# A change to a kernel

A Trainium2 kernel in raw Bass. Each change is traced through the code before it is run; then its result is given, and at the end why.

## The inputs

From the reference program:

~~~python
D_MODEL = 1024
BATCH = 1
SEQ = 512
DEPTH = 1
CTX_LEN = 256
GRID_W = 64
EPS = 1e-6
CHUNK = 128
A_GROUPS = 8
A_WIDTH = 1024
A_GROUP_DIM = A_WIDTH // A_GROUPS
N_HEADS = 16
N_KV_HEADS = 4
HEAD_DIM = 64
B_WIDTH = N_HEADS * HEAD_DIM
KV_WIDTH = N_KV_HEADS * HEAD_DIM
WINDOW = 128
BLOCK = 128
ROPE_BASE = 10000.0
N_EXPERTS = 16
CAPACITY_FACTOR = 2
D_EXPERT = 2048
OFF_U = 0
OFF_VA = OFF_U + A_WIDTH
OFF_Q = OFF_VA + A_WIDTH
OFF_K = OFF_Q + B_WIDTH
OFF_VB = OFF_K + KV_WIDTH
OFF_GATE = OFF_VB + KV_WIDTH
IN_COLS = OFF_GATE + 2 * D_MODEL
N_META = 16
N_DIR = 2
RWKV_HEADS = 8
RWKV_WIDTH = RWKV_HEADS * HEAD_DIM
DECAY_LORA = 64
ICL_LORA = 64
GATE_LORA = 160
LNX_EPS = 64e-5
ATTN_Q_HEADS = 8
ATTN_KV_HEADS = 2
ATTN_GROUP = ATTN_Q_HEADS // ATTN_KV_HEADS
ATTN_Q_WIDTH = ATTN_Q_HEADS * HEAD_DIM
ATTN_KV_WIDTH = ATTN_KV_HEADS * HEAD_DIM
Q_BLOCK = 128
ROPE_THETA = 10000.0
AXIS_DIM = HEAD_DIM // 2
AXIS_FREQS = AXIS_DIM // 2
D_FF = 4 * D_MODEL
NORM_EPS = 1e-6
def setup_inputs(seed=0):
    out = dict(first_inputs(seed))
    for name, value in second_inputs(seed + 1).items():
        if name != "x":
            out[name + "_2"] = value
    for name, value in third_inputs(seed + 2).items():
        if name != "x":
            out[name + "_3"] = value
    return out
def setup_inputs(seed=0):
    import zlib
    import numpy as np
    out = dict(_drawn_inputs(seed))
    spreads = {}
    factors = {'norm1_g': 2.829,
     'b_merge_gate': 8.0,
     'gmlp_ln_g': 4.497,
     'gmlp_ln_b': 8.0,
     'b_spatial': 8.0,
     'attn_sink': 64.0,
     'norm2_g': 3.139,
     'k_norm_g_2': 2.892,
     'pre_norm_3': 8.0,
     'post_norm_3': 8.0,
     'even_conv_b_3': 64.0,
     'ret_gn_3': 200.0,
     'q_a_norm_3': 8.0,
     'kv_a_norm_3': 8.0}
    for name, (base, spread) in spreads.items():
        noise = np.random.default_rng([zlib.crc32(name.encode()), seed]).standard_normal(out[name].shape)
        drawn = base * np.exp(spread * noise) if base else spread * noise
        out[name] = __import__('jax').numpy.asarray(drawn.astype(out[name].dtype))
    for name, factor in factors.items():
        out[name] = (out[name] * factor).astype(out[name].dtype)
    return out
~~~

## The kernel

This version passes the check below. Parts that the changes do not touch are left out, as marked.

~~~python
from contextlib import ExitStack, contextmanager
import numpy as np
import concourse.bass as bass
from concourse import mybir
ALU = mybir.AluOpType
ACT = mybir.ActivationFunctionType
AX = mybir.AxisListType
F32 = mybir.dt.float32
I32 = mybir.dt.int32
P = 128
D = 1024
KC = D // P
# ... lines 13 to 18 left out
BANKS = 8
EXPERTS, CAP, DFF = 16, 64, 2048
EXPERT_TILES = 12
LB = 64
NBLK = 9
# ... lines 24 to 26 left out
    ident = np.eye(P)
# ... lines 28 to 30 left out
    for half, m in ((16, rot16), (32, rot32)):
# ... lines 32 to 53 left out
    before = np.where(a[None] >= a[:, None], 0, neg)
    after = np.where(a[None] <= a[:, None], 0, neg)
# ... lines 56 to 59 left out
    before = [p < f, p > f]
# ... lines 61 to 83 left out
    at, where = 0, {}
# ... lines 85 to 96 left out
        self.sem, self.base, self.sent = sem, 0, 0
    def add(self, by):
        self.sent += by
        return by
# ... lines 101 to 107 left out
        self.engine, self.count = engine, count
# ... lines 109 to 111 left out
class Core:
    def __init__(self, nc, ctx, dram):
# ... lines 114 to 127 left out
        self.psum = ctx.enter_context(nc.psum_tensor("banks", [P, BANKS * 512], F32))
        self.bank = [self.psum[:, 512 * i:512 * i + 512] for i in range(BANKS)]
# ... lines 130 to 144 left out
        self.side = [{k: count(f"side{i}_{k}") for k in ("squared", "summed", "kept", "rooted", "inverse", "spread", "chunk", "shifted", "step")}
                     for i in range(6)]
# ... lines 147 to 158 left out
        self.tiles, self.named, self.issued, self.done = [], {}, 0, 0
# ... lines 160 to 168 left out
        at = self.pcols[name] + i
        return self.param[rows, at:at + 1]
    def use_params(self, which, at=0):
        first = at
# ... lines 173 to 176 left out
    def plan(self, name, w, c0, c1, k0=0, k1=None, wide=SLOT_COLS):
        k1 = w.shape[0] if k1 is None else k1
        groups = []
        for c in range(c0, c1, wide):
            cw = min(wide, c1 - c)
            group = []
            for k in range(k0, k1, KC * P):
                rows = min(KC * P, k1 - k)
                src = w[k:k + rows, c:c + cw].rearrange("(k p) c -> p k c", p=P)
# ... lines 186 to 193 left out
        self.slot, self.turn, self.before, last, turns = [], [], [], {}, [0] * SLOTS
# ... lines 195 to 201 left out
    def issue_weights(self, engine, upto):
        limit = len(self.tiles) if self.weight_limit is None else self.weight_limit
        while self.issued < limit:
            n = self.issued
            src, kc, cw = self.tiles[n]
# ... lines 207 to 224 left out
class DenseStage:
    def __init__(self, core, jobs, banks=range(BANKS), before=(), lanes=(), loads=(), pool_too=False):
        self.pool_too = pool_too
        self.core, self.banks, self.before, self.lanes, self.loads = core, list(banks), before, lanes, loads
        self.ready = {}
        self.emptied = {"act": core.read_act, "dve": core.read_dve}
        self.work, self.units, self.first = [], [], {}
# ... lines 232 to 251 left out
    def after(self, name, i, other, j, by=1):
# ... lines 253 to 255 left out
        sem = self.emptied[unit["by"]]
        engine.wait_ge(sem.sem, sem.at(unit["nth"]))
    def tensor(self, pe):
        core = self.core
        at = 0
        for group, gs in self.work:
            kcs = sum(kc for _, _, kc, _ in group)
            for n, kk0, kc, cw in group:
                core.weight_ready(pe, n)
                w = core.ring_tile(n)
                for i, u in enumerate(gs):
# ... lines 267 to 270 left out
                    for k in range(kc):
# ... lines 272 to 275 left out
                        to = out if g == 1 else out[32 * (k % g):32 * (k % g) + 32]
# ... lines 277 to 284 left out
        core = self.core
# ... lines 286 to 304 left out
        for i, _ in enumerate(main):
# ... lines 306 to 308 left out
        for _, lane in lanes:
# ... lines 310 to 312 left out
        core = self.core
# ... lines 314 to 360 left out
def units_of(x, tokens, read, by="act", post=None, first=0):
# ... lines 362 to 374 left out
class Norm(Side):
    def __init__(self, core, sems, x, kc, tokens, squares, out, gain, n, eps=1e-6, shift=None, square=None, post=None, banks=(0, 2, 6),
                 keep=None, root_at=32):
        self.parted = False
        self.core, self.s, self.x, self.kc, self.tokens, self.squares, self.out = core, core.side[sems], x, kc, tokens, squares, out
        self.gain, self.n, self.eps, self.shift, self.square, self.post = gain, n, eps, shift, square, post
        self.wide = min(4, kc) if kc != 3 else 2
        bank = lambda i: core.psum[:, 512 * i:]
        self.part, self.sums, self.spread = bank(banks[0])[:, 0:tokens], bank(banks[1]), bank(banks[2])[:, 0:tokens]
# ... lines 384 to 386 left out
        sem = self.s["shifted" if self.shift else "chunk"]
# ... lines 388 to 398 left out
        core, s, mm, tokens = self.core, self.s, self.core.nc.tensor.matmul, self.tokens
# ... lines 400 to 411 left out
        for i, (t0, m) in enumerate(token_tiles(tokens)):
# ... lines 413 to 416 left out
        core, s, mm, tokens = self.core, self.s, self.core.nc.tensor.matmul, self.tokens
        if not self.parted:
            pe.wait_ge(s["inverse"].sem, s["inverse"].at(1))
        for i, (t0, m) in enumerate(token_tiles(tokens)):
# ... lines 421 to 425 left out
        core, s, nc, tokens = self.core, self.s, self.core.nc, self.tokens
# ... lines 427 to 436 left out
        ins = root(core, self.root[:, 0:full], self.sums[:, 0:full], self.n, self.eps)
# ... lines 438 to 451 left out
    def dve_sums(self, dve):
        core, s, nc, tokens = self.core, self.s, self.core.nc, self.tokens
        if self.square == "dve":
            for k in range(self.kc):
                self.x_ready(dve, k)
                of = self.x[:, k, 0:tokens]
# ... lines 458 to 461 left out
        ins = nc.vector.reciprocal(self.root[:, 0:full], self.root[:, 0:full])
# ... lines 463 to 484 left out
class TwoNorms(Side):
    def __init__(self, core, sems, x, squares, gain_squared, gain, out, keeps, root, meta=None):
        self.core, self.s, self.x, self.squares, self.gain_squared, self.gain, self.out = core, core.side[sems], x, squares, gain_squared, gain, out
        self.keeps, self.meta = keeps, meta
        self.part, self.sums, self.second = core.bank[0:2], core.bank[2], core.bank[3]
        self.first, self.both, self.spread_meta = core.bank[5], core.bank[7], core.bank[6][:, SEQ - META:SEQ]
# ... lines 491 to 493 left out
    def pe(self, pe):
        core, s, mm = self.core, self.s, self.core.nc.tensor.matmul
        ones, ident, first32 = core.c("common", "ones"), core.c("common", "ident"), core.c("common", "first32")
# ... lines 497 to 515 left out
        for to, r in ((self.both, self.r12), (self.first, self.r1)):
# ... lines 517 to 521 left out
        core, s, nc = self.core, self.s, self.core.nc
# ... lines 523 to 557 left out
class FirstNorm(Side):
    def __init__(self, norms, gain):
        self.norms, self.gain, self.s = norms, gain, norms.core.side[5]
    def dve(self, dve):
        n, s = self.norms, self.norms.s
        for k in range(KC):
            dve.wait_ge(s["spread"].sem, s["spread"].at(2))
            ins = n.core.nc.vector.scalar_tensor_tensor(out=n.x[:, k, :], in0=n.x[:, k, :], scalar=self.gain(k), in1=n.first, op0=ALU.mult, op1=ALU.mult)
# ... lines 566 to 568 left out
class NormAgain(Side):
    def __init__(self, core, sems, x, root, gain, out):
        self.core, self.s, self.x, self.gain, self.out = core, core.side[sems], x, gain, out
# ... lines 572 to 575 left out
    def pe(self, pe):
        core, s, mm, ident = self.core, self.s, self.core.nc.tensor.matmul, self.core.c("common", "ident")
# ... lines 578 to 589 left out
class HeadNorm(Side):
    def __init__(self, core, sems, x, chunks, tokens, squares, keep, sel, pick, per, n, eps, gain, out, banks, root, first=None,
                 after=None, scale=None, floor=None):
        self.after, self.scale, self.floor = after, scale, floor
        self.core, self.s, self.x, self.chunks, self.tokens, self.squares, self.keep = core, core.side[sems], x, chunks, tokens, squares, keep
        self.sel, self.pick, self.per, self.n, self.eps, self.gain, self.out, self.root = sel, pick, per, n, eps, gain, out, root
        self.groups = [range(c, min(c + 4, chunks)) for c in range(0, chunks, 4)]
        bank = lambda i: core.psum[:, 512 * i:]
        self.part, self.sums, self.spread = bank(banks[0])[:, 0:tokens], bank(banks[1]), [bank(b)[:, 0:tokens] for b in banks[2:]]
        self.first = first
        tiles = token_tiles(tokens)
        self.col = lambda t, c: (t * chunks + c) * per
    def pe(self, pe):
        core, s, mm, tokens, per = self.core, self.s, self.core.nc.tensor.matmul, self.tokens, self.per
        for i, cs in enumerate(self.groups):
# ... lines 605 to 622 left out
        nb, ident = len(self.spread), core.c("common", "ident")
# ... lines 624 to 636 left out
        core, s, nc, tokens = self.core, self.s, self.core.nc, self.tokens
        for i, cs in enumerate(self.groups):
# ... lines 639 to 651 left out
        ins = root(core, self.root[:, 0:self.col(full, 0)], self.sums[:, 0:self.col(full, 0)], self.n, self.eps)
# ... lines 653 to 659 left out
        core, s, nc, tokens = self.core, self.s, self.core.nc, self.tokens
        for _ in self.groups:
# ... lines 662 to 673 left out
        for at in roots:
# ... lines 675 to 687 left out
        self.core, self.s, self.x, self.chunks, self.tokens, self.sel, self.n = core, core.side[sems], x, chunks, tokens, sel, n
        self.sums = [core.psum[:, 512 * b:512 * b + tokens] for b in banks]
    def pe(self, pe):
        core, s = self.core, self.s
# ... lines 692 to 710 left out
    def __init__(self, core, sems, x, chunks, tokens, rot, cos, sin, banks, tmp, first=None):
        self.core, self.s, self.x, self.chunks, self.tokens = core, core.side[sems], x, chunks, tokens
        self.rot, self.cos, self.sin, self.first = rot, cos, sin, first
# ... lines 714 to 716 left out
        core, s = self.core, self.s
# ... lines 718 to 730 left out
        core, s, nc = self.core, self.s, self.core.nc
# ... lines 732 to 745 left out
        for _ in range(self.n):
# ... lines 747 to 750 left out
        self.core, self.s, self.x, self.out, self.chunks, self.tokens, self.first = core, core.side[sems], x, out, chunks, tokens, first
# ... lines 752 to 778 left out
def copy_to(core, dst):
    def read(eng, ps, ch, t0, t1):
        to = dst[0:ps.shape[0], ch, t0:t1]
        if eng == "act":
            return core.nc.scalar.copy(to, ps)
        return core.nc.vector.tensor_copy(to, ps)
# ... lines 785 to 801 left out
def attention(core, pairs, scale, rows, probs, dv, base=0, gate=None, rest=None):
    nc, ident = core.nc, core.c("common", "ident")
# ... lines 804 to 813 left out
    with core.stage() as block:
        @block.tensor
        def _(pe):
            def scores(i):
# ... lines 818 to 821 left out
                for s, count in enumerate(steps):
                    for j in range(count):
                        for h in range(2):
                            products, at, cols = heads[h][0][s]
# ... lines 826 to 828 left out
            def turn(i):
                m, heads = pairs[i][0], pairs[i][1]
                tails = []
                for h in range(2):
# ... lines 833 to 836 left out
                    for b, (_, kp) in enumerate(blocks):
                        lo = heads[h][1] - base + b * P
                        of = row[i % 2][h][0:m, lo:lo + kp]
# ... lines 840 to 858 left out
            def values(i):
# ... lines 860 to 864 left out
                def product(h, b):
                    v, kp = heads[h][4][b]
                    at = 512 * h + b * P if b < 4 else TAIL + P * h
                    to = out[64 * h:64 * h + 64, 0:m] if one_pass else out[:, P * h:P * h + m]
                    return nc.tensor.matmul(to, v, (probs if b < 4 else rest)[i % 2][0:kp, at:at + m], start=b == 0, stop=b == len(heads[h][4]) - 1)
# ... lines 870 to 883 left out
        def _(dve):
# ... lines 885 to 903 left out
            def keep(i):
# ... lines 905 to 907 left out
                of, r = result[:, 0:256], rest[i % 2]
                if one_pass:
                    ins = nc.vector.tensor_tensor(dest, of[:, 0:m], r[:, R:R + m], ALU.mult)
                else:
                    halves = lambda t: t.rearrange("p (h t) -> p h t", h=2)
                    ins = nc.vector.tensor_tensor(dest, halves(of), halves(r[:, R - 256:R]), ALU.mult)
# ... lines 914 to 929 left out
        def _(act):
# ... lines 931 to 945 left out
            def copy_rest(i):
# ... lines 947 to 957 left out
                nc.scalar.copy(rest[i % 2][:, a:b], turned[:, a:b]).then_inc(t_read.sem, t_read.add(1))
# ... lines 959 to 1071 left out
def first_block(core):
    nc, dram = core.nc, core.dram
    X, H, S2, S3, S4, S5, S6 = [s[:, :].rearrange("p (k t) -> p k t", k=KC) for s in core.slab]
    x, h = X[:, :, META:], H[:, :, 0:SEQ]
    flat = [s[:, :] for s in core.slab]
    ident = core.c("common", "ident")
# ... lines 1078 to 1099 left out
    with core.stage() as block:
        @block.sync
        def _(sp):
            for dst, src in pairs:
                sp.dma_start(dst, src).then_inc(core.loaded.sem, core.loaded.add(16))
# ... lines 1105 to 1131 left out
        def _(act):
# ... lines 1133 to 1139 left out
            for i in range(4):
                act.wait_ge(core.weight_used.sem, i + 1)
                nc.scalar.copy(rows_a[:, i, :], core.bank[3 + i][:, :]).then_inc(core.ada["rows"].sem, core.ada["rows"].add(1))
# ... lines 1143 to 1223 left out
    ada = AdaTurn(core, lambda i: rows_b[:, i % 2, :], core.bank[5], at, lambda pe, i: stage.wait_evicted(pe, f"ada{4 + i}", 0), len(stage.units))
# ... lines 1225 to 1270 left out
def expert_choice(core, x, h):
    nc, dram = core.nc, core.dram
    flat = [s[:, :] for s in core.slab]
    ones, ident = core.c("common", "ones"), core.c("common", "ident")
# ... lines 1275 to 1286 left out
    with core.stage() as block:
# ... lines 1288 to 1316 left out
        def _(act):
            for g in range(8):
                act.wait_ge(core.p2a.sem, core.p2a.at(g + 1))
                nc.scalar.copy(htok[:, g // 2, (g % 2) * 512:(g % 2) * 512 + 512], core.bank[1 + g % 4][:, :]).then_inc(core.a2p.sem, core.a2p.add(1))
# ... lines 1321 to 1346 left out
def experts(core, x, htok, rank, aff, iota):
    nc = core.nc
    ident = core.c("common", "ident")
    flat = [s[:, :] for s in core.slab]
# ... lines 1351 to 1360 left out
    G, U, T, Y = core.bank[0:4]
# ... lines 1362 to 1371 left out
    with core.stage() as block:
        @block.sync
        def _(sp):
            for dst, src in ahead_of:
                sp.dma_start(dst, src).then_inc(core.loaded.sem, core.loaded.add(16))
# ... lines 1377 to 1466 left out
        def _(act):
            def fetch(i):
                act.wait_ge(moe["xe_full"].sem, moe["xe_full"].at(2 * i + 1))
                nc.scalar.copy(xe[i % 2][:, 0:4, :].rearrange("p k s -> p (k s)"), XB[0][:, :]).then_inc(moe["xe_act"].sem, moe["xe_act"].add(1))
            def keep_spread(i):
                act.wait_ge(moe["spread_full"].sem, moe["spread_full"].at(i + 1))
                nc.scalar.copy(spread[i % 2], XB[0][:, :]).then_inc(moe["spread_read"].sem, moe["spread_read"].add(1))
# ... lines 1474 to 1526 left out
            def add(i):
                for ch in range(KC):
                    dve.wait_ge(moe["comb_full"].sem, moe["comb_full"].at(KC * i + ch + 1))
                    if i >= 1:
                        dve.wait_ge(moe["added"].sem, moe["added"].at(KC * (i - 1) + ch + 1))
                    nc.vector.scalar_tensor_tensor(out=x[:, ch, :], in0=CB[ch % 2][:, :], scalar=core.mod[:, 40 + ch, 0:1], in1=x[:, ch, :],
                                                   op0=ALU.mult, op1=ALU.add).then_inc(moe["added"].sem, moe["added"].add(1))
# ... lines 1534 to 1593 left out
class Gates(Side):
    def __init__(self, core, sems, z, weights, g, tokens, shifted):
        self.core, self.s, self.z, self.weights, self.g, self.tokens, self.shifted = core, core.side[sems], z, weights, g, tokens, shifted
# ... lines 1597 to 1608 left out
    def act(self, act):
# ... lines 1610 to 1615 left out
        for i, (c, a, b) in enumerate(self.units):
            act.wait_ge(s["summed"].sem, s["summed"].at(i + 1))
            nc.scalar.copy(self.g[:, c, a:b], self.core.bank[6 + i % 2][:, 0:b - a]).then_inc(s["chunk"].sem, s["chunk"].add(1))
# ... lines 1619 to 1622 left out
def second_block(core):
    nc, dram = core.nc, core.dram
    X, H, S2, S3, S4, S5, S6 = [s.rearrange("p (k t) -> p k t", k=KC) for s in core.slab]
    spare = core.ring[SLOTS - 1][:, :, :]
    T = TOK2
# ... lines 1628 to 1670 left out
    flat = lambda t: Carve(t[:, :, :].rearrange("p k c -> p (k c)"))
# ... lines 1672 to 1677 left out
    pieces = [RwkvPiece(core, m, slots[m % 2], S4, S5, S6) for m in range(4)]
# ... lines 1679 to 1792 left out
    def relu_squared(eng, ps, ch, t0, t1):
        to = hidden[:, ch, t0:t1]
        nc.scalar.activation(to, ps, ACT.Relu).then_inc(core.act_step.sem, core.act_step.add(1))
# ... lines 1796 to 1808 left out
class Carve:
    def __init__(self, region):
        self.region, self.at = region, 0
    def __call__(self, n):
        self.at += n
        assert self.at <= self.region.shape[1]
        return self.region[:, self.at - n:self.at]
def in_turn(running):
    while running:
        running = [r for r in running if next(r, "end") != "end"]
# ... lines 1819 to 1830 stand in the diff
        self.AUin, self.VT = units(take(512)), take(P)
        self.BT, self.KT = (take(256).rearrange("p (d c) -> p d c", d=2) for _ in range(2))
        self.BKc = late.rearrange("p (j d t) -> p j d t", j=2, d=2)
        self.RB, self.RK = self.D, self.X
class RwkvSlot:
    def __init__(self, homes):
        sizes = {"AR": 4 * WIDE, "BK": 4 * WIDE, "G": 2 * NBLK * 64, "H": 2 * NBLK * 64, "Rhat": 2 * WIDE, "Vp": WIDE, "PC": 2 * NBLK}
        m = {name: homes[name](size) for name, size in sizes.items()}
        self.AR, self.BK = (m[n].rearrange("p (d j t) -> p d j t", d=2, j=2) for n in ("AR", "BK"))
# ... lines 1840 to 1851 left out
LEVELS = (2, 4, 8, 16, 32)
# ... lines 1853 to 1884 left out
class Factors(Side):
# ... lines 1886 to 1917 left out
    def act(self, act):
# ... lines 1919 to 1940 left out
        nc.scalar.activation(w.BK[:, :, 0, 0:T], w.AR[:, :, 1, 0:T], ACT.Exp, scale=-DECAY_SCALE).then_inc(r["taken"].sem, r["taken"].add(1))
        nc.scalar.activation(w.AR[:, :, 0, 0:T], w.AR[:, :, 0, 0:T], ACT.Exp, scale=DECAY_SCALE)
        act.wait_ge(r["taken"].sem, r["taken"].at(p + 1))
        nc.scalar.activation(w.AR[:, :, 1, 0:T], w.AR[:, :, 1, 0:T], ACT.Exp, scale=DECAY_SCALE).then_inc(r["powers"].sem, r["powers"].add(1))
# ... lines 1945 to 1947 left out
        nc.scalar.copy(w.Vp[:, 0:T], w.v).then_inc(r["values"].sem, r["values"].add(1))
        for _ in range(4):
            yield
    def pool(self, pool):
        w, p, nc, r, T = self.w, self.p, self.core.nc, self.core.rwkv, TOK2
        tt = nc.gpsimd.tensor_tensor
# ... lines 1954 to 1964 left out
        tt(w.AR[:, :, 1, 0:T], w.AR[:, :, 1, 0:T], both_dirs(w.r), ALU.mult).then_inc(r["factors"].sem, r["factors"].add(1))
        for _ in range(4):
            yield
    def dve(self, dve):
        core, w, p, nc, r, T = self.core, self.w, self.p, self.core.nc, self.core.rwkv, TOK2
        tt, icl, t1, t2, goes_on = nc.vector.tensor_tensor, self.icl, self.t1, self.t2, self.goes_on
# ... lines 1971 to 2005 left out
        for s, (a, b) in enumerate(self.halves):
            dve.wait_ge(r["bonus_full"].sem, r["bonus_full"].at(2 * p + s + 1))
            nc.vector.scalar_tensor_tensor(out=w.v[:, a:b], in0=self.bank[:, 0:b - a], scalar=0.5, in1=w.Vp[:, a:b],
                                           op0=ALU.mult, op1=ALU.mult).then_inc(r["bonus_read"].sem, r["bonus_read"].add(1))
            yield
def recurrence(core, pieces, streams, factors, ahead):
    nc, ident, eye64 = core.nc, core.c("common", "ident"), core.c("common", "eye64")
    head = core.c("common", "head")
    T, L, LAST = TOK2, len(LEVELS), NBLK - 1
    halves = splits_of(T)
    masks = lambda n: core.c("second", n).rearrange("p (d t) -> p d t", d=2)
# ... lines 2017 to 2022 stand in the diff
    last_piece = lambda parts: max(p for p, _, _, _ in parts)
    def tokens_of(parts, c):
        for p, t0, n, c0 in parts:
            if c0 <= c < c0 + n:
                return pieces[p], slice(t0 + LB * (c - c0), t0 + LB * (c - c0) + LB)
    scan_bank = core.bank[6]
    r = core.rwkv
    plan = RwkvPlan(len(pieces), len(streams))
    pre_at, scan_at = [], []
# ... lines 2032 to 2050 left out
    with core.stage() as block:
# ... lines 2052 to 2057 left out
        def _(pe):
            mm = nc.tensor.matmul
            def scan(p, w):
                for c in range(1, LAST + 1):
# ... lines 2062 to 2070 left out
                    for n, b in enumerate(outputs_of(c)):
                        before = [(0, b - 1)] * (b > 0) + [(1, b + 1)] * (b < LAST)
                        for i, (d, src) in enumerate(before):
                            for h in range(2):
                                last = mm(scan_bank[half[h], P + LB * n:P + LB * n + LB], w.Hs[half[h], d, src, :],
                                          w.Rhat[half[h], d, b * LB:(b + 1) * LB], start=i == 0, stop=i == len(before) - 1)
                    last.then_inc(r["scan_full"].sem, r["scan_full"].add(1))
                    yield
            def tiles(st, start, jobs):
                yield from idle_until(0, start)
                for i, parts in enumerate(jobs):
# ... lines 2082 to 2102 stand in the diff
                        pe.wait_ge(r["factors"].sem, r["factors"].at(last_piece(parts)))
# ... lines 2104 to 2128 stand in the diff
                            pe.wait_ge(st.masked.sem, st.masked.at((L - 1) * i + l + 1))
# ... lines 2130 to 2148 stand in the diff
                        for c in cs:
                            for h in range(2):
                                to = st.AB[half[h], c, :]
                                A, U = (lambda d: st.AU[half[c], 2 * h + d, 0:64]), (lambda d: st.AU[half[c], 2 * h + d, 64:P])
                                RB, RK = (lambda d: st.RB[half[c], 2 * h + d, :]), (lambda d: st.RK[half[c], 2 * h + d, :])
                                BT, KT, V = (lambda d: st.BT[half[c], d, half[h]]), (lambda d: st.KT[half[c], d, half[h]]), st.VT[half[c], half[h]]
                                at, lhsT, rhs, start, stop = (
                                    (0, A(0), RB(0), True, True), (64, A(1), RB(1), True, True),
                                    (128, U(0), RB(0), True, False), (128, V, RK(0), False, False),
                                    (128, U(1), RB(1), False, False), (128, V, RK(1), False, True),
# ... lines 2159 to 2162 left out
                    last.then_inc(st.to_dve.sem, st.to_dve.add(1))
# ... lines 2164 to 2166 left out
        def _(act):
            def scan(p, w):
                for c in range(1, LAST + 1):
                    yield
            def tiles(st, start, jobs):
                yield from idle_until(0, start)
                for i, parts in enumerate(jobs):
                    W, cs = P, range(2)
                    full = lambda n: act.wait_ge(st.to_act.sem, st.to_act.at(TO_ACT * i + n))
# ... lines 2176 to 2199 stand in the diff
                    if last_piece(parts) >= 2:
                        act.wait_ge(r["states"].sem, r["states"].at(LAST * (last_piece(parts) - 1)))
                    for p, t0, n, c in parts:
                        w, b = pieces[p], t0 // LB
                        if n == 2:
                            nc.scalar.copy(w.Z[:, t0:t0 + P].rearrange("p (c t) -> p c t", c=2), st.AB[:, :, 128:192])
                        else:
                            nc.scalar.copy(w.Z[:, t0:T], st.AB[:, c, 128:128 + T - t0])
                        ins = nc.scalar.copy(w.Hs[:, :, b:b + n, :].rearrange("p d b c -> p b d c"),
# ... lines 2209 to 2213 left out
        def _(pool):
            tt = nc.gpsimd.tensor_tensor
# ... lines 2216 to 2218 left out
            def tiles(st, start, jobs):
                yield from idle_until(0, start)
                for i, parts in enumerate(jobs):
                    W = P
                    yield
                    if last_piece(parts):
                        pool.wait_ge(r["ready"].sem, r["ready"].at(last_piece(parts)))
                    if i >= 1:
                        pool.wait_ge(st.to_act.sem, st.to_act.at(TO_ACT * (i - 1) + 5))
# ... lines 2228 to 2235 left out
                    for l in range(L - 1):
                        pool.wait_ge(st.to_act.sem, st.to_act.at(TO_ACT * i + 2 + l))
# ... lines 2238 to 2245 left out
        def _(dve):
            tt = nc.vector.tensor_tensor
# ... lines 2248 to 2258 left out
            def tiles(st, start, jobs):
                yield from idle_until(0, start)
                for i, parts in enumerate(jobs):
                    W, cs = P, range(2)
                    full = lambda k: dve.wait_ge(st.to_dve.sem, st.to_dve.at(TO_DVE * i + k))
                    x_done = lambda k: dve.wait_ge(st.to_act.sem, st.to_act.at(TO_ACT * i + k))
                    read = lambda ins: ins.then_inc(st.dve_read.sem, st.dve_read.add(1))
                    product = lambda j: st.AB[0:W, :, j * P:(j + 1) * P].rearrange("p h (d t) -> p h d t", d=2)
                    tile_step = Chain(dve, st.dve_step)
                    if i >= 1:
                        dve.wait_ge(st.act_read.sem, st.act_read.at(ACT_READ * i))
# ... lines 2270 to 2276 stand in the diff
                    nc.vector.tensor_copy(by_unit(st.raw)[0:W], product(0))
                    read(tt(by_unit(st.NT)[0:W], product(2), of(strict, W), ALU.mult))
                    yield
# ... lines 2280 to 2287 stand in the diff
                    tt(by_unit(st.RB)[0:W], product(0), of(upto, W), ALU.mult)
                    read(tt(by_unit(st.RK)[0:W], product(1), of(upto, W), ALU.mult))
                    yield
                    full(L + 2)
                    for p, t0, n, c0 in parts:
                        w = pieces[p]
                        by_block = lambda a: a.rearrange("p d (c t) -> p d c t", c=n)
                        tt(by_block(w.Rhat[:, :, t0:t0 + LB * n]), st.AB[:, c0:c0 + n, 0:P].rearrange("p c (d t) -> p d c t", d=2),
                           by_block(w.AR[:, :, 1, t0:t0 + LB * n]), ALU.add)
                        for c in range(c0, c0 + n):
                            b = t0 // LB + c - c0
                            for d in range(2):
                                ins = nc.vector.scalar_tensor_tensor(out=w.G[:, d, b, :], in0=eye64, scalar=w.PC[:, d, b:b + 1],
# ... lines 2301 to 2336 left out
class Angles(Side):
    def __init__(self, core, sems, where, ang, loads):
        self.core, self.s, self.where, self.ang, self.loads = core, core.side[sems], where, ang, loads
# ... lines 2340 to 2350 left out
    def dve(self, dve):
# ... lines 2352 to 2359 left out
        for to, ahead in ((self.sin, 0.0), (self.cos, 0.25)):
# ... lines 2361 to 2374 left out
            nc.vector.tensor_scalar(to, to, 3.1415925, -3.1415925, ALU.min, ALU.max).then_inc(self.s["step"].sem, self.s["step"].add(1))
# ... lines 2376 to 2380 left out
def third_block(core, out):
# ... lines 2382 to 2405 left out
    def silu_after(n):
        def read(eng, ps, ch, t0, t1):
            nc.scalar.wait_ge(conv_done.sem, conv_done.at(n(ch)))
            return nc.scalar.activation(u[:, ch, :], ps, ACT.Silu)
# ... lines 2410 to 2445 left out
    for side, c0 in ((latents[0], 0), (latents[1], 3)):
        side.x_ready = lambda act, k, c0=c0: stage.wait_evicted(act, "latent", c0 + k)
# ... lines 2448 to 2468 left out
    for j in range(4):
        for n in range(4):
            hi, t = (n + 1) * P, slice(n * P, (n + 1) * P)
            heads = []
            for h in range(2):
                rows, hd = slice(64 * h, 64 * h + 64), 2 * j + h
                products = [(qn[:, hd, t], kn[:, hd, 0:hi]), (qr[rows, j, t], kr[rows, 0, 0:hi])]
# ... lines 2476 to 2501 left out
class Retention(Side):
# ... lines 2503 to 2515 left out
    def pe(self, pe):
        core, r, mm, ident = self.core, self.core.ret, self.core.nc.tensor.matmul, self.core.c("common", "ident")
# ... lines 2518 to 2565 left out
    def dve(self, dve):
# ... lines 2567 to 2571 left out
        for n in range(4):
# ... lines 2573 to 2578 left out
            for h in range(2):
                ins = nc.vector.tensor_tensor(self.score[:, h], by4(self.scores[h]), self.intra[:, :, h, :], ALU.mult)
            ins.then_inc(r["scores_read"].sem, r["scores_read"].add(1))
            yield
            if n < 3:
# ... lines 2584 to 2586 left out
                else:
                    dve.wait_ge(r["values_full"].sem, r["values_full"].at(n + 1))
                    for m in range(4):
                        ins = nc.vector.scalar_tensor_tensor(out=self.state[:, m], in0=self.state[:, m], scalar=self.gamma[:, m:m + 1],
# ... lines 2591 to 2661 left out
~~~

## The check

Each version is built for the chip and then run in the instruction-level simulator with its race detector on. The run must end, and the outputs must be finite and agree with the reference within bounds. A version can fail by a data race, a semaphore race, a deadlock, NaN or inf, wrong values, a read of memory that it has not written, or a refusal by the build. The simulator fills memory that was never written with NaN and refuses most reads of bytes that still belong to an earlier tile. The race detector takes semaphore waits and drains, with what follows from them, as order. Queue order serves between TensorE's matmuls and transposes, except in the row-tile case below; on another engine it does not order a compute instruction's write after an earlier compute instruction's read, whatever the distance. It also counts as data races, when nothing orders them, two engines on one PSUM bank and 32-partition quadrant, reads included; two matmuls from different row tiles of one tiling mode into one bank and quadrant; and two Pool instructions in which different Q7 cores both read or both write the same 16 partitions, the cores being counted from each operand's start partition. A wait on an engine's compute instruction covers its earlier compute instructions. Most reads of SBUF or PSUM bytes last written under another tensor's name are refused, padding included.

## Change 1, to the kernel above

~~~diff
--- before.py
+++ after.py
@@ -1819,12 +1819,12 @@
 class RwkvStream:
     def __init__(self, core, i, square, early, late):
         self.AB = core.psum[:, 1024 * i:1024 * i + 1024].rearrange("p (b c) -> p b c", b=2)
-        self.A, self.B = self.AB[:, 0, :], self.AB[:, 1, :]
+        self.flat = core.psum[:, 1024 * i:1024 * i + 1024]
         self.to_act, self.to_dve, self.act_read, self.dve_read, self.dve_step, self.scaled, self.masked = core.tile[i]
         units = lambda t: t.rearrange("p (u t) -> p u t", u=4)
         take = Carve(square)
         self.both = take(512)
-        self.D, self.DT = units(self.both[:, 0:256]), units(self.both[:, 256:512])
+        self.DT, self.D = units(self.both[:, 0:256]), units(self.both[:, 256:512])
         self.X, self.M, self.NT, self.raw = (units(take(256)) for _ in range(4))
         self.AU = units(take(512))
         take = Carve(early)
@@ -2017,6 +2017,8 @@
     strict, upto = masks("strict"), masks("upto")
     level = {b: masks(f"level{b}") for b in (1, 2, 4, 8, 16, 32)}
     half = [slice(0, 64), slice(64, P)]
+    home = lambda u, c: half[c]
+    away = lambda u, c: half[1 - c] if u else half[c]
     by_unit = lambda t: t.rearrange("p (h d) t -> p h d t", h=2)
     of = lambda mask, W: mask[0:W].unsqueeze(1).broadcast_to([W, 2, 2, 64])
     blocks = lambda t: t.rearrange("p (b l) -> p b l", l=LB)
@@ -2082,21 +2084,30 @@
                     W, cs = P, range(2)
                     act_read = lambda n: pe.wait_ge(st.act_read.sem, st.act_read.at(ACT_READ * i + n))
                     dve_read = lambda n: pe.wait_ge(st.dve_read.sem, st.dve_read.at(DVE_READ * i + n))
-                    def products(pairs_of):
-                        for j, (lhsT, rhs) in enumerate(pairs_of):
+                    def products(pairs_of, target=lambda u, c: half[c]):
+                        for j, lhsT, rhs in pairs_of:
                             for d in range(2):
                                 for c in cs:
                                     for h in range(2):
                                         w, tok = tokens_of(parts, c)
                                         side = {"a": w.AR[half[h], d, 0, tok], "r": w.AR[half[h], d, 1, tok],
                                                 "b": w.BK[half[h], d, 0, tok], "k": w.BK[half[h], d, 1, tok]}
-                                        last = mm(st.AB[half[c], h, j * P + d * 64:j * P + d * 64 + 64], side[lhsT], side[rhs], start=True, stop=True)
+                                        last = mm(st.AB[target(2 * h + d, c), h, j * P + d * 64:j * P + d * 64 + 64], side[lhsT], side[rhs],
+                                                  start=True, stop=True)
                         return last
-                    def diagonal(to, lhsT, rhs):
-                        for u in range(4):
+                    def crossing(first, every, n, lhsT, rhs, source, target):
+                        for u in (1, 0, 2, 3):
                             for c in cs:
-                                n = rhs(u)[half[c]].shape[1]
-                                last = mm(to[half[c], u * n:(u + 1) * n], lhsT[half[c], u, :], rhs(u)[half[c]], start=True, stop=True)
+                                last = mm(st.flat[target(u, c), first + every * u:first + every * u + n], lhsT[source(u, c), u, :], rhs[source(u, c), u, :],
+                                          start=True, stop=True)
+                        return last
+                    def both_updates():
+                        for ud, ut in ((1, 0), (2, 1), (3, 2), (0, 3)):
+                            for c in cs:
+                                mm(st.flat[home(ud, c), 448 + 64 * ud:512 + 64 * ud], st.DT[away(ud, c), ud, :], st.X[away(ud, c), ud, :], start=True, stop=True)
+                            for c in cs:
+                                last = mm(st.flat[away(ut, c), 192 + 64 * ut:256 + 64 * ut], st.X[away(ut, c), ut, :], st.DT[away(ut, c), ut, :],
+                                          start=True, stop=True)
                         return last
                     if last_piece(parts):
                         pe.wait_ge(r["ready"].sem, r["ready"].at(last_piece(parts)))
@@ -2104,25 +2115,30 @@
                     if i >= 1:
                         act_read(0)
                         dve_read(0)
-                    last = products((("b", "a"), ("a", "b"), ("k", "a")))
+                    products(((1, "a", "b"), (0, "b", "a"), (2, "k", "a")))
+                    last = products(((3, "b", "a"),), away)
                     last.then_inc(st.to_act.sem, st.to_act.add(1))
                     yield
                     dve_read(1)
-                    for j in range(3):
-                        src = lambda p: (pieces[p].AR[:, 0, 0], pieces[p].AR[:, 1, 0], pieces[p].Vp)[j]
-                        if len(parts) == 1:
-                            p, t0, _, _ = parts[0]
-                            nc.tensor.transpose(st.A[:, j * P:(j + 1) * P], src(p)[:, t0:t0 + P], ident)
-                        else:
-                            for p, t0, _, c in parts:
-                                mm(st.A[half[c], j * P:(j + 1) * P], src(p)[:, t0:t0 + LB], ident, start=True, stop=True)
-                    diagonal(st.B, st.M, lambda u: st.D[:, u, :]).then_inc(st.to_act.sem, st.to_act.add(1))
+                    if len(parts) == 1:
+                        p, t0, _, _ = parts[0]
+                        nc.tensor.transpose(st.flat[:, 2 * P:3 * P], pieces[p].Vp[:, t0:t0 + P], ident)
+                    else:
+                        for p, t0, _, c in parts:
+                            mm(st.flat[half[c], 2 * P:3 * P], pieces[p].Vp[:, t0:t0 + LB], ident, start=True, stop=True)
+                    for d, (a, b), to in ((0, (0, 64), home), (0, (64, P), lambda u, c: away(2, c)), (1, (0, P), lambda u, c: away(1, c))):
+                        for c in cs:
+                            w, tok = tokens_of(parts, c)
+                            mm(st.flat[to(0, c), d * P + a:d * P + b], w.AR[:, d, 0, tok], ident[:, a:b], start=True, stop=True)
+                    crossing(384, P, 64, st.M, st.D, home, away).then_inc(st.to_act.sem, st.to_act.add(1))
                     yield
                     for l in range(L):
                         act_read(1 + l)
                         if l < L - 1:
-                            diagonal(st.A[:, 0:256], st.DT, lambda u: st.X[:, u, :])
-                        diagonal(st.A[:, 256:512], st.X, lambda u: st.DT[:, u, :]).then_inc(st.to_dve.sem, st.to_dve.add(1))
+                            last = both_updates()
+                        else:
+                            last = crossing(192, 64, 64, st.X, st.DT, away, away)
+                        last.then_inc(st.to_dve.sem, st.to_dve.add(1))
                         yield
                         if l < L - 1:
                             dve_read(2 + l)
@@ -2130,19 +2146,19 @@
                             if l == 0:
                                 for u in range(4):
                                     for c in cs:
-                                        mm(st.B[half[c], 256 + 64 * u:320 + 64 * u], st.NT[half[c], u, :], st.VT[half[c], half[u // 2]],
+                                        mm(st.flat[away(u, c), 448 + P * u:512 + P * u], st.NT[half[c], u, :], st.VT[half[c], half[u // 2]],
                                            start=True, stop=True)
                             if l in (1, 2):
                                 pe.wait_ge(st.scaled.sem, st.scaled.at(i + 1))
                                 for d in range(2):
-                                    nc.tensor.transpose(st.B[0:W, 256 + P * d:384 + P * d], st.BKc[:, l - 1, d, 0:W], ident)
-                            diagonal(st.B[:, 0:256], st.M, lambda u: st.D[:, u, :]).then_inc(st.to_act.sem, st.to_act.add(1))
+                                    nc.tensor.transpose(st.flat[:, P * d:P * d + P], st.BKc[:, l - 1, d, :], ident)
+                            crossing(384, P, 64, st.M, st.D, home, away).then_inc(st.to_act.sem, st.to_act.add(1))
                             yield
                     dve_read(L + 1)
-                    diagonal(st.B, st.DT, lambda u: st.AUin[:, u, :]).then_inc(st.to_act.sem, st.to_act.add(1))
+                    crossing(384, P, P, st.DT, st.AUin, away, home).then_inc(st.to_act.sem, st.to_act.add(1))
                     yield
                     act_read(L + 1)
-                    products((("b", "r"), ("k", "r"))).then_inc(st.to_dve.sem, st.to_dve.add(1))
+                    products(((0, "b", "r"), (1, "k", "r"))).then_inc(st.to_dve.sem, st.to_dve.add(1))
                     yield
                     dve_read(L + 2)
                     for k in range(12):
@@ -2176,24 +2192,24 @@
                     read = lambda ins: ins.then_inc(st.act_read.sem, st.act_read.add(1))
                     yield
                     full(2)
-                    nc.scalar.copy(st.X[0:W], st.B[0:W, 0:256].rearrange("p (u t) -> p u t", u=4))
-                    nc.scalar.copy(by_unit(st.AUin)[0:W, :, :, 0:64], st.A[0:W, 0:256].rearrange("p (d h c) -> p h d c", d=2, h=2))
-                    read(nc.scalar.copy(st.VT[0:W, :], st.A[0:W, 256:384]))
+                    crossed = st.flat[:, 384:384 + 4 * P].rearrange("p (u c) -> p u c", u=4)
+                    nc.scalar.copy(st.X, crossed[:, :, 0:64])
+                    nc.scalar.copy(by_unit(st.AUin)[:, :, :, 0:64], st.flat[:, 0:256].rearrange("p (d h c) -> p h d c", d=2, h=2))
+                    read(nc.scalar.copy(st.VT, st.flat[:, 256:384]))
                     yield
                     for l in range(1, L):
                         yield
                         full(2 + l)
-                        ins = nc.scalar.copy(st.X[0:W], st.B[0:W, 0:256].rearrange("p (u t) -> p u t", u=4))
-                        extra = st.B[0:W, 256:512]
+                        ins = nc.scalar.copy(st.X, crossed[:, :, 0:64])
                         if l == 1:
-                            ins = nc.scalar.copy(st.AUin[0:W, :, 64:P], extra.rearrange("p (u c) -> p u c", u=4))
+                            ins = nc.scalar.copy(st.AUin[:, :, 64:P], crossed[:, :, 64:P])
                         if l in (2, 3):
-                            ins = nc.scalar.copy((st.BT, st.KT)[l - 2][0:W], extra.rearrange("p (d c) -> p d c", d=2))
+                            ins = nc.scalar.copy((st.BT, st.KT)[l - 2], st.flat[:, 0:256].rearrange("p (d c) -> p d c", d=2))
                         read(ins)
                         yield
                     yield
                     full(L + 2)
-                    read(nc.scalar.copy(st.AU[0:W], st.B[0:W, :].rearrange("p (u c) -> p u c", u=4)))
+                    read(nc.scalar.copy(st.AU, crossed))
                     yield
                     yield
                     act.wait_ge(st.dve_read.sem, st.dve_read.at(DVE_READ * (i + 1)))
@@ -2270,7 +2286,7 @@
                     x_done(1)
                     for d in range(2):
                         tt(by_unit(st.D)[0:W, :, d, :], product(1)[:, :, d, :], level[1][0:W, 1 - d].unsqueeze(1).broadcast_to([W, 2, 64]), ALU.mult)
-                    tile_step(tt(by_unit(st.DT)[0:W], product(0), of(level[1], W), ALU.mult))
+                    tile_step(tt(by_unit(st.DT)[0:W], product(3), of(level[1], W), ALU.mult))
                     tt(st.both[0:W].rearrange("p (u t) -> p u t", u=8), st.both[0:W].rearrange("p (u t) -> p u t", u=8),
                        eye64[0:W].unsqueeze(1).broadcast_to([W, 8, 64]), ALU.add)
                     tt(by_unit(st.M)[0:W], product(0), of(level[2], W), ALU.mult)
@@ -2280,8 +2296,8 @@
                     yield
                     for l in range(L):
                         full(1 + l)
-                        now = slice(0 if l < L - 1 else 256, 512)
-                        read(tt(st.both[0:W, now], st.both[0:W, now], st.A[0:W, now], ALU.add))
+                        n = 512 if l < L - 1 else 256
+                        read(tt(st.both[:, 0:n], st.both[:, 0:n], st.flat[:, 192:192 + n], ALU.add))
                         yield
                         yield
                     full(L + 1)
~~~

### Trace

1. The hunks, in order.
- RwkvStream: `A`, `B` give way to `flat`, 1024 PSUM columns (first bank 0–511, second 512–1023). `DT` is now `both[0:256]`, `D` is `both[256:512]`.
- `home(u,c)=half[c]`; `away(u,c)` is the other half for u=1,2,3 and the same half for u=0.
- `products` takes an explicit slot j and a target; `diagonal` becomes `crossing`; `both_updates` is new.
- A fourth product "b","a" goes to slot 3 at `away`; the transposes of AR become matmuls against slices of `ident`.
- Level loop: new PSUM columns for the updates, the NT·VT product and the BKc transposes.
- ScalarE copies read `crossed` = flat 384–895 and flat 0–383.
- VectorE: `DT` comes from `product(3)`; the add reads flat 192 onward.
No semaphore count changes.

2. Layout in SBUF. `D`, `M`, `NT`, `VT` hold chunk c at partitions `half[c]` (home). `DT` is filled from slot 3, written at `target(2*h+d, c)` = away, with u = 2h+d as in `by_unit`. `X` is copied from `crossing(384,P,64,M,D,home,away)`, so it is away too. The masks and `eye64` apply to both halves; their contents lie in lines left out.

3. Do the values of `both_updates` land where the add expects them? The D update is `DT[away].T @ X[away]` to home at 448+64·ud: 448, 512, 576, 640. The DT update is `X.T @ DT` to away at 192+64·ut: 192, 256, 320, 384. The add pairs `both[0:512]` with flat 192–703: DT with 192–447, D with 448–703. At l=4, n=256 takes DT only, and `crossing(192,64,64,...)` writes 192–447. These agree.

4. `AUin` must be away for `crossing(384,P,P,DT,AUin,away,home)`. Columns 0:64 of unit (h,d) come from flat column d·128+h·64. Unit 0 (d=0, columns 0–63) goes home, which equals away(0). Unit 2 (d=0, 64–127) goes to away(2). Units 1 and 3 (d=1, 128–255) go to away(1), which is swapped like away(3). Columns 64:128 come from flat 448+128u at away(u,c), and `crossed[:,u,64:P]` is 384+128u+64. The same columns. `AU` comes out home, which the final products read as `st.AU[half[c], ...]`.

5. Overwrites inside a trip. X columns are 384–447, 512–575, 640–703, 768–831; the l=0 extras are 448–511, 576–639, 704–767, 832–895; disjoint. The BKc transposes at 0–255 follow `dve_read(2 + l)`, after the add has read 192–703, and ScalarE reads them after `full(2 + l)`. The next `both_updates` waits `act_read(1 + l)`. VT at 256–383 and A at 0–255 follow `dve_read(1)`, which sits on the NT instruction and so covers the `product(3)` read. The last `crossing` fills 384–895 after `dve_read(L + 1)`.

6. Two engines on one bank: ScalarE now reads both banks in every step, and VectorE's add reads both. The chain is matmuls → `full(2+l)` → ScalarE → `act_read` → matmuls → `to_dve` → VectorE → `dve_read`; each link is a wait, so no two of them overlap.

7. Row tiles. The Trainium skill, page "PSUM — Partial Sum Buffer", states that writes from different row tiles of one tiling mode into one bank and quadrant collide and need synchronisation by software. The row tile follows the operands' start partition (0 or 64), the quadrants follow the output partitions. Each K=64, M=64 matmul gets (row, bank, output half); within one bank and half the row must stay the same between waits.

8. `products`: row is `half[h]`, bank is h. Row fixes the bank whatever the target, so slot 3 adds no clash.

9. `crossing(384,P,...,home,away)`: u=0 writes bank 0 with row c, half c. u=1,2,3 write bank 1 with row c, half 1−c. Bank 0: row equals half; bank 1: row is the opposite half. The l=0 NT·VT matmuls: u=0 at 448 bank 0, row c, half c; u≥1 at 576, 704, 832 in bank 1, row c, half 1−c. Same pattern, so the two sets share banks safely.

10. `both_updates`. D update, ud=0: column 448, bank 0, row away(0,c)=c, half c. ud=1,2,3: columns 512–703, bank 1, row 1−c, half c. DT update: columns 192–447, bank 0, row and half both away(ut,c). Bank 0 again has row equal to half, bank 1 the opposite. The l=4 crossing is away to away in bank 0: row equals half.

11. `crossing(384,P,P,DT,AUin,away,home)`: u=0 at 384–511, bank 0, row c, half c; u=1,2,3 at 512, 640, 768, bank 1, row 1−c, half c. No output crosses column 512. This set ends with `to_act`; the next `products`, whose row-to-bank map differs, stands behind `act_read(L + 1)`. The first products and the following crossing are parted by `dve_read(1)`; the r-products and the final sums by `dve_read(L + 2)`.

12. The new AR matmuls have K=128, M=64, one row tile at partition 0, outputs of 64 or 128 columns in bank 0. They share bank 0 with the u=0 crossing with no wait between, but in another tiling mode; the check counts only tiles of one mode and gives queue order otherwise. All use `start=True, stop=True`, so the cleared written-bits harm no open group; the data of other columns stays.

13. A leftover name? `st.A` or `st.B` in an unprinted line would stop the build. The printed uses are all replaced, and lines 2159–2162 follow `to = st.AB[...]`; they are left out. `parts` with n=2 or two single chunks both resolve in `tokens_of` for c=0,1, as `products` already requires.

14. Slot 3 at AB[:, h, 384:512] is written for both c, covering 128 partitions, before `x_done(1)`: the increment sits on the last matmul of the fourth product, and matmuls complete in order. `raw`, `M` keep `product(0)` at home. `RB`=D and `RK`=X are rewritten from home products after `full(L + 1)`, when every read of X and D by TensorE is done. The Pool lines that update `M` from `raw` are left out.

15. Weighing. Layouts close at steps 2–4, columns at step 5, cross-engine banks at step 6. The riskiest new access is the ud=0 update at column 448 sharing bank 0 with the DT updates; `away(0,c)=half[c]` keeps row equal to half and closes it. The forecast is a pass.

Verdict before the run: it passes the check (chance of passing: 82 in 100).

### Result

The version passed the check. It also gave the right result on a Trainium2 chip.

## Why change 1 passed

A near version failed with a data race:

~~~text
PsumBankConflict: PSUM bank conflict (core 0): PE WRITE(banks) and the earlier PE WRITE(banks) both use PSUM bank 1, partitions 0-31, and nothing orders them: the earlier instruction is PE instruction #4105 and engine PE is only synchronized with PE instructions through #4102. PSUM collision: two Tensor Engine matmuls from different row tiles (stationary operands at SBUF partitions 64 and 0, tiling mode 64x64) write the same PSUM bank quadrant (partitions 0-63 and 0-63) without ordering. The PE array runs different row tiles of one tiling mode concurrently; on trn2 this is NRT error 1004 (PSUM_COLLISION) at 4 or more fp32 columns per matmul and silently wrong sums at 1-2 columns.
[cut]
~~~

From that version to this one (the hunks that bear on the fault; 4 others are left out):

~~~diff
--- before.py
+++ after.py
@@ -2096,16 +2096,16 @@
                                                   start=True, stop=True)
                         return last
-                    def crossing(to, lhsT, rhs, source, target):
+                    def crossing(first, every, n, lhsT, rhs, source, target):
                         for u in (1, 0, 2, 3):
                             for c in cs:
-                                n = rhs(u)[half[c]].shape[1]
-                                last = mm(to[target(u, c), u * n:(u + 1) * n], lhsT[source(u, c), u, :], rhs(u)[source(u, c)], start=True, stop=True)
+                                last = mm(st.flat[target(u, c), first + every * u:first + every * u + n], lhsT[source(u, c), u, :], rhs[source(u, c), u, :],
+                                          start=True, stop=True)
                         return last
                     def both_updates():
                         for ud, ut in ((1, 0), (2, 1), (3, 2), (0, 3)):
                             for c in cs:
-                                mm(st.A[home(ud, c), 64 * ud:64 * ud + 64], st.DT[away(ud, c), ud, :], st.X[away(ud, c), ud, :], start=True, stop=True)
+                                mm(st.flat[home(ud, c), 448 + 64 * ud:512 + 64 * ud], st.DT[away(ud, c), ud, :], st.X[away(ud, c), ud, :], start=True, stop=True)
                             for c in cs:
-                                last = mm(st.A[away(ut, c), 256 + 64 * ut:320 + 64 * ut], st.X[away(ut, c), ut, :], st.DT[away(ut, c), ut, :],
+                                last = mm(st.flat[away(ut, c), 192 + 64 * ut:256 + 64 * ut], st.X[away(ut, c), ut, :], st.DT[away(ut, c), ut, :],
                                           start=True, stop=True)
                         return last
@@ -2121,17 +2121,15 @@
                     yield
                     dve_read(1)
-                    crossing(st.B, st.M, lambda u: st.D[:, u, :], home, away)
-                    for u in range(4):
-                        h, d = u // 2, u % 2
+                    if len(parts) == 1:
+                        p, t0, _, _ = parts[0]
+                        nc.tensor.transpose(st.flat[:, 2 * P:3 * P], pieces[p].Vp[:, t0:t0 + P], ident)
+                    else:
+                        for p, t0, _, c in parts:
+                            mm(st.flat[half[c], 2 * P:3 * P], pieces[p].Vp[:, t0:t0 + LB], ident, start=True, stop=True)
+                    for d, (a, b), to in ((0, (0, 64), home), (0, (64, P), lambda u, c: away(2, c)), (1, (0, P), lambda u, c: away(1, c))):
                         for c in cs:
                             w, tok = tokens_of(parts, c)
-                            mm(st.A[away(u, c), d * P + 64 * h:d * P + 64 * h + 64], w.AR[half[h], d, 0, tok], ident[half[h], half[h]], start=True, stop=True)
-                    if len(parts) == 1:
-                        p, t0, _, _ = parts[0]
-                        last = nc.tensor.transpose(st.A[:, 2 * P:3 * P], pieces[p].Vp[:, t0:t0 + P], ident)
-                    else:
-                        for p, t0, _, c in parts:
-                            last = mm(st.A[half[c], 2 * P:3 * P], pieces[p].Vp[:, t0:t0 + LB], ident, start=True, stop=True)
-                    last.then_inc(st.to_act.sem, st.to_act.add(1))
+                            mm(st.flat[to(0, c), d * P + a:d * P + b], w.AR[:, d, 0, tok], ident[:, a:b], start=True, stop=True)
+                    crossing(384, P, 64, st.M, st.D, home, away).then_inc(st.to_act.sem, st.to_act.add(1))
                     yield
                     for l in range(L):
@@ -2149,14 +2147,14 @@
                                 for u in range(4):
                                     for c in cs:
-                                        mm(st.B[away(u, c), 256 + 64 * u:320 + 64 * u], st.NT[half[c], u, :], st.VT[half[c], half[u // 2]],
+                                        mm(st.flat[away(u, c), 448 + P * u:512 + P * u], st.NT[half[c], u, :], st.VT[half[c], half[u // 2]],
                                            start=True, stop=True)
                             if l in (1, 2):
                                 pe.wait_ge(st.scaled.sem, st.scaled.at(i + 1))
                                 for d in range(2):
-                                    nc.tensor.transpose(st.B[0:W, 256 + P * d:384 + P * d], st.BKc[:, l - 1, d, 0:W], ident)
-                            crossing(st.B[:, 0:256], st.M, lambda u: st.D[:, u, :], home, away).then_inc(st.to_act.sem, st.to_act.add(1))
+                                    nc.tensor.transpose(st.flat[:, P * d:P * d + P], st.BKc[:, l - 1, d, :], ident)
+                            crossing(384, P, 64, st.M, st.D, home, away).then_inc(st.to_act.sem, st.to_act.add(1))
                             yield
                     dve_read(L + 1)
-                    crossing(st.B, st.DT, lambda u: st.AUin[:, u, :], away, home).then_inc(st.to_act.sem, st.to_act.add(1))
+                    crossing(384, P, P, st.DT, st.AUin, away, home).then_inc(st.to_act.sem, st.to_act.add(1))
                     yield
                     act_read(L + 1)
~~~

The change lets a unit's output go to the other partition half: `away = lambda u, c: half[1 - c] if u else half[c]`. Unit 0 keeps row tile equal to output half, while units 1 to 3 swap.

The deciding rule comes from the Trainium skill, page "PSUM — Partial Sum Buffer", and the message repeats it: matmuls from different row tiles of one tiling mode must not write one bank and quadrant unordered.

In the near version `crossing(st.B, st.M, ..., home, away)` put all four units in `st.B`, bank 1 of the first stream. With order `(1, 0, 2, 3)`, unit 1 at c=1 has its stationary operand at partition 64 and writes partitions 0-63. Unit 0 at c=0 follows from partition 0 onto the same partitions. This is likely the pair #4105 and its successor; the message does not name them.

Here `crossing(384, P, 64, ...)` puts unit 0 at columns 384-447 in the first bank and units 1 to 3 at 512, 640 and 768 in the second. `448 + 64 * ud` and `448 + P * u` split the same way, and the DT updates at 192-447 keep row equal to half. Each bank and half sees one row tile of the 64x64 mode between waits. The original `diagonal` was safe because source and target were both `half[c]`. The chip run gave the right result.

The trace in hindsight. Steps 9 to 11 decided it: they tabulate row tile, bank and output half for the crossings, the updates and the NT·VT matmuls, and wherever source and target differ they find unit 0 alone on the first-bank side of column 512. One detail of step 6 is too wide: at l=4 the add reads flat 192-447, the first bank only; the chain of waits it gives still holds. Steps 2, 13 and 14 rested on left-out lines (mask contents, leftover `st.A` or `st.B`, the Pool update of `M`); the pass settles all three for these inputs. Step 12 rested on the check's wording about tiling modes for the K=128 matmuls beside the 64x64 crossing; the simulator accepted it and the chip run gave the right result.

To carry over. When a change makes 64-row matmuls write an output half other than their operands' half, list row tile, PSUM bank and output quadrants for every matmul between two TensorE waits that cover the earlier matmuls. Unless a wait that covers the earlier matmul or an explicit drain parts them, each bank and quadrant must see one row tile of that tiling mode; here the column offsets around a bank boundary decide it.
